# A change to a kernel

A Trainium2 kernel in raw Bass. Each change is traced through the code before it is run; then its result is given, and at the end why.

## The inputs

From the reference program:

~~~python
D_MODEL = 1024
BATCH = 1
SEQ = 512
DEPTH = 1
ROPE_THETA = 500000.0
EPS = 1e-6
Q_BLOCK = 128
NEG = -1e30
MLA_HEADS = 8
MLA_NOPE = 64
MLA_ROPE = 32
MLA_QK = MLA_NOPE + MLA_ROPE
MLA_V = 64
MLA_Q_LORA = 768
MLA_KV_LORA = 256
NSA_HEADS = 8
NSA_KV_GROUPS = 2
NSA_REP = NSA_HEADS // NSA_KV_GROUPS
NSA_HEAD = 64
NSA_ROT = NSA_HEAD // 4
CMP_LEN = 32
CMP_STRIDE = 16
CMP_HIDDEN = 256
SEL_LEN = 64
SEL_TOP = 8
SEL_Q_BLOCK = 64
WINDOW = 256
N_NSA_BRANCH = 3
FORCE_BONUS = 1e4
KV_W = NSA_KV_GROUPS * NSA_HEAD
N_BRANCH = 2
D_FF = -(-8 * D_MODEL // (3 * 256)) * 256
N_MOD = 6
IN_SIZES = (MLA_Q_LORA, MLA_KV_LORA, MLA_ROPE, NSA_HEADS * NSA_HEAD,
            KV_W, KV_W, KV_W, KV_W, KV_W, KV_W,
            NSA_HEADS * N_NSA_BRANCH, D_MODEL, D_MODEL)
D_IN = sum(IN_SIZES)
DEPTH_2 = 2
HEAD_DIM = 64
N_HEADS = D_MODEL // HEAD_DIM
N_HEADS_A = N_HEADS // 4
N_HEADS_B = N_HEADS // 4
N_HEADS_C = N_HEADS - N_HEADS_A - N_HEADS_B
WIDTH_A = N_HEADS_A * HEAD_DIM
def setup_inputs(seed=0):
    out = dict(first_inputs(seed))
    for name, value in second_inputs(seed + 1).items():
        if name != "x":
            out[name + "_2"] = value
    return out
def setup_inputs(seed=0):
    import zlib
    import numpy as np
    out = dict(_drawn_inputs(seed))
    spreads = {}
    factors = {'norm1_gain': 8.0,
     'mla_q_a_gain': 8.0,
     'mla_kv_a_gain': 8.0,
     'mla_q_gain': 8.0,
     'mla_k_gain': 8.0,
     'nsa_q_gain': 8.0,
     'nsa_kc_gain': 8.0,
     'nsa_ks_gain': 8.0,
     'nsa_kw_gain': 8.0,
     'cmp_pos_k': 8.0,
     'cmp_w1_k': 3.048,
     'cmp_w2_k': 3.172,
     'cmp_pos_v': 4.097,
     'norm2_gain': 7.092,
     'g_mix_2': 2.992,
     'lambda_k1_2': 4.108,
     'lambda_q2_2': 2.84,
     'g_diff_2': 42.848,
     'g_ffn_2': 7.945,
     'conv_b_2': 15.498,
     'g_final_2': 22.924}
    for name, (base, spread) in spreads.items():
        noise = np.random.default_rng([zlib.crc32(name.encode()), seed]).standard_normal(out[name].shape)
        drawn = base * np.exp(spread * noise) if base else spread * noise
        out[name] = __import__('jax').numpy.asarray(drawn.astype(out[name].dtype))
    for name, factor in factors.items():
        out[name] = (out[name] * factor).astype(out[name].dtype)
    return out
~~~

## The kernel

This version passes the check below. Parts that the changes do not touch are left out, as marked.

~~~python
import math
from contextlib import ExitStack
import numpy as np
import concourse.bass as bass
from concourse import mybir
D_MODEL, SEQ = 1024, 512
P = 128
KD = D_MODEL // P
TT = SEQ // P
LAYERS = 2
MLA_HEADS, MLA_NOPE, MLA_ROPE, MLA_V = 8, 64, 32, 64
MLA_QK = MLA_NOPE + MLA_ROPE
Q_LORA, KV_LORA = 768, 256
HEADS, GROUPS, HD = 8, 2, 64
REP = HEADS // GROUPS
ROT = HD // 4
# ... lines 17 to 21 left out
D_FF = 2816
FB = D_FF // P
SLAB, PIECE = 2048, 512
# ... lines 25 to 31 left out
DIFF = 32
N_IN, N_TAIL, N_QB, N_KVB, N_GATE, N_OM, N_ON, N_WOUT = 8, 2, 3, 1, 8, 2, 2, 4
N_UP, N_DOWN, N_IN2 = D_FF // 128, FB // 2, 12
# ... lines 35 to 38 left out
HALVED = N_UP - 4
OPERAND = {"M1": "A11", "M5": "S1", "M4": "A22", "M6": "S2", "M2": "A12", "M3": "S4", "M7": "S3"}
RING = 8
class Products:
    def __init__(self, n_slabs):
        self.order = []
# ... lines 45 to 53 left out
        self.at = {p: j for j, p in enumerate(self.order)}
        total = len(self.order)
        self.slot = [j % RING for j in range(total - 4)] + [4, 5, 6, 7]
        self.before, held = [], {}
        for j, slot in enumerate(self.slot):
            self.before.append(held.get(slot))
            held[slot] = j
        self.after = {before: j for j, before in enumerate(self.before) if before is not None}
        self.free = [max(held[0], held[1]), max(held[2], held[3])]
        self.done, self.pool_low, self.dve_low = [], [], []
        done = pool = vec = 0
        for what, _ in self.order:
            done += what != "M4"
            vec += OPERAND[what] in ("S1", "S4")
            pool += OPERAND[what] in ("A11", "S2", "A12", "S3")
            self.done.append(done)
# ... lines 70 to 92 stand in the diff
        return self.highs + 7 * n + SEVEN.index(what) + 1
    def low(self, n, what):
        if what in ("M5", "V", "M3"):
            order = ("M5", "V", "M3") if n else ("M5", "M3", "V")
            return self.dve_lows + 3 * n + order.index(what) + 1
        return self.pool_lows + 4 * n + {"M1": 1, "M6": 2, "M2": 3, "M7": 4}[what]
    def used(self, n, what):
        return self.done + 6 * n + SEVEN.index(what) + 1
    def gate_slab(self, n):
        return self.up + PLAIN + 2 * n
# ... lines 103 to 108 stand in the diff
                  ("conv_w", LAYERS * 3 * 2 * FB), ("conv_b", LAYERS * 2 * FB)):
# ... lines 110 to 128 left out
def build(nc, xT_d, slabs_d, ada_d, c_d, cols_d, rows_d, consts_d, strips_d, pos_d, cpos_d,
# ... lines 130 to 132 left out
    ds = bass.ds
    ctx = ExitStack()
    with ctx:
        def sb(name, shape, dt=f32):
            return ctx.enter_context(nc.sbuf_tensor(name, shape, dt))
        def sem(name):
            return ctx.enter_context(nc.semaphore(name))
        xT = sb("xT", [P, KD, SEQ])
        raw = sb("raw", [P, 2, SLAB])
        w_hi = sb("w_hi", [P, 2, SLAB], f32r)
        w_lo = sb("w_lo", [P, 2, SLAB], f32r)
        aux = sb("aux", [P, 2, D_MODEL])
# ... lines 145 to 160 left out
        def at(name, offset, shape, dt=f32):
            n = 4 * int(np.prod(shape[1:]))
            assert offset + n <= arena_size, (name, offset + n)
            return nc.alloc_sbuf_tensor_at(name, shape, dt, offset=arena_at + offset)
# ... lines 165 to 229 left out
        f_hi = at("f_hi", 0, [P, KD, SEQ], f32r)
        f_lo = at("f_lo", 16384, [P, KD, SEQ], f32r)
        a_hi = at("a_hi", 32768, [P, FB, SEQ], f32r)
        a_lo = at("a_lo", 77824, [P, FB, SEQ], f32r)
        u_hi = at("u_hi", 86016, [P, KD, SEQ], f32r)
# ... lines 235 to 248 left out
        z2 = at("z2", 32768, [P, 6, TT, 512])
        t4 = at("t4", 81920, [P, KD + 1, SEQ])
        T2 = at("T2", 0, [P, 16, SEQ])
        T2a = at("T2a", 57344, [P, 8, SEQ])
        T2b = aux[:].rearrange("p a (b s) -> p (a b) s", s=SEQ)
# ... lines 254 to 260 stand in the diff
        tok = stats[:, 248:252]
# ... lines 262 to 265 left out
        PS = ctx.enter_context(nc.psum_tensor("PS", [P, 8, 512], f32))
# ... lines 267 to 288 left out
        eps_c = small[:, 0:1]
# ... lines 290 to 298 left out
        slab_loaded = [sem("slab_loaded0"), sem("slab_loaded1")]
        hi_done, slab_split, slab_used = sem("hi_done"), sem("slab_split"), sem("slab_used")
# ... lines 301 to 304 left out
        x_ready, sq_ready, mean_ready, root_ready = sem("x_ready"), sem("sq_ready"), sem("mean_ready"), sem("root_ready")
        pair_ready, squares_folded = sem("pair_ready"), sem("squares_folded")
        part_ready, part_hi, part_low = sem("part_ready"), sem("part_hi"), sem("part_low")
        banks_drained, bank_done, bank_free = sem("banks_drained"), sem("bank_done"), sem("bank_free")
        rotated, lam_summed = sem("rotated"), sem("lam_summed")
# ... lines 310 to 316 stand in the diff
        angles_ready, trig_ready = sem("angles_ready"), sem("trig_ready")
# ... lines 318 to 334 left out
# ... lines 335 to 341 stand in the diff
# ... lines 342 to 346 left out
        w_summed, op_hi, op_pool_low, op_dve_low = sem("w_summed"), sem("op_hi"), sem("op_pool_low"), sem("op_dve_low")
        op_used, snapped = sem("op_used"), sem("snapped")
        c11_taken, c12_taken, c21_taken, c22_taken = (sem("c11_taken"), sem("c12_taken"), sem("c21_taken"),
# ... lines 350 to 355 stand in the diff
        F_HALVED = N_UP - HALVED
# ... lines 357 to 385 left out
        def gate_of(f):
            if f < PLAIN:
                half, b = f // 2 % 2, f % 2
# ... lines 389 to 394 stand in the diff
# ... lines 395 to 472 left out
        def _(pool):
# ... lines 474 to 499 left out
            def layer_low(layer, ct):
# ... lines 501 to 503 left out
                def low(n, what):
                    pool.wait_ge(op_hi, ct.high(n, what))
                    return nc.gpsimd.tensor_tensor(pair_ring(w_lo, ct, n, what), pair_operand(ct, n, what),
                                                   pair_ring(w_hi, ct, n, what).bitcast(f32), ALU.subtract)
# ... lines 508 to 518 left out
                for n in range(PAIRS):
# ... lines 520 to 530 left out
                    if n + 1 < PAIRS:
                        for what in ("M1", "M6", "M2"):
                            low(n + 1, what).then_inc(op_pool_low, 1)
                for a, b in ((0, 512), (512, 1024), (1024, 1536), (1536, 2048)):
                    pool.wait_ge(op_hi, ct.highs + 7 * PAIRS + (1 if b < 2048 else 2))
                    last = nc.gpsimd.tensor_tensor(w_lo[:, g, a:b], raw[:, g, a:b], w_hi[:, g, a:b].bitcast(f32),
                                                   ALU.subtract)
                last.then_inc(slab_split, 1)
# ... lines 539 to 544 stand in the diff
                    if name in ("S1", "S4"):
                        continue
                    if name == "A22":
                        pool.wait_ge(w_summed, 4 * n + 4)
                    pool.wait_ge(op_hi, j + 1)
# ... lines 550 to 555 left out
                def low(j):
                    pool.wait_ge(piece_hi, 4 * n + j + 1)
                    nc.gpsimd.tensor_tensor(w_lo[:, n, cuts[j]], raw[:, n, cuts[j]], w_hi[:, n, cuts[j]].bitcast(f32),
                                            ALU.subtract).then_inc(piece_split, 1)
# ... lines 560 to 634 left out
            for n in [mlp0] + [mlp0 + N_UP + N_DOWN + layer * PER_LAYER + first for layer in range(LAYERS)
                               for first in (0, N_IN2 + N_WOUT)]:
                run(at, n)
                at = n + 2
# ... lines 639 to 644 stand in the diff
                    whole_low(n + 2)
# ... lines 646 to 648 left out
                    pool.wait_ge(op_hi, len(PRODUCTS.order) + 2)
# ... lines 650 to 659 left out
            def __init__(self):
                self.meets = self.slab = self.drain = self.norms = self.bank = 0
                self.tile = self.value = self.map = self.pair = self.acopies = self.dcopies = 0
                self.turn = self.turn_a = self.turn_d = self.part = self.ffn = self.conv = 0
                self.x = self.free = self.pairs = self.roots = self.mixes = self.folds = 0
# ... lines 665 to 676 left out
        M_SLOTS, P_SLOTS, PT_SLOTS, P_PAIRS = 2, 4, 3, 8
# ... lines 678 to 823 left out
        def turn_split(src, hi, lo, n, gains=None):
# ... lines 825 to 833 left out
        def _(pe):
# ... lines 835 to 891 left out
            def squares_mean(t, bank):
                at_.folds += 1
# ... lines 894 to 927 stand in the diff
                wh, wl = slab_view(w_hi, slot, nk, n), slab_view(w_lo, slot, nk, n)
                steps = ([(k, b) for b in order for k in range(nk)] if order
# ... lines 930 to 1030 left out
            def gates():
# ... lines 1032 to 1036 left out
                for q in range(4):
                    pe.wait_ge(banks_drained, at_.drain + q + 1)
# ... lines 1039 to 1041 left out
            def early_pair(base, layer):
# ... lines 1043 to 1049 stand in the diff
            def up_pairs(layer):
                ct = COUNTS[layer]
                base, par = at_.slab, at_.slab % 2
                ready = part_waits()
# ... lines 1054 to 1430 left out
            for layer in range(LAYERS):
# ... lines 1432 to 1442 left out
                def head_turns(k):
                    if k == 2:
                        pe.wait_ge(banks_drained, drained5)
                    for n in {2: (0, 1), 3: (2, 3), 4: (4, 5), 5: (6,), 6: (7,)}.get(k, ()):
# ... lines 1447 to 1453 stand in the diff
# ... lines 1454 to 1506 left out
        def _(act):
# ... lines 1508 to 1525 left out
            def high_parts(t, hi, shift=None):
                for k in range(KD):
# ... lines 1528 to 1530 left out
                    else:
                        A(hi[:, k, :], t[:, k, :], ACT.Identity, bias=shift[:, k:k + 1]).then_inc(part_hi, 1)
                at_.part += KD
            def gained(t, hi, gain):
                A(small[:, 8:9], eps_c, ACT.Sqrt)
                for k in range(KD):
# ... lines 1537 to 1561 stand in the diff
                        act.wait_ge(turned, at_.turn + n + 1)
                    for dst, scale in acts:
                        A(dst, PS[0:w, n % 8, :], ACT.Copy, scale=scale).then_inc(turned_act, 1)
# ... lines 1565 to 1629 left out
            def take(c, bank0, n):
                act.wait_ge(slab_used, n)
                A(z[:, c, :, :], PS[:, bank0:bank0 + 4, :], ACT.Copy).then_inc(banks_drained, 1)
# ... lines 1633 to 1772 left out
            def early_parts(t, gain, third):
                A(small[:, 8:9], eps_c, ACT.Sqrt)
# ... lines 1775 to 1781 stand in the diff
                act.wait_ge(mean_ready, at_.norms)
                at_.roots += 1
                A(t[:, KD, :], PS[:, 4, :], ACT.Sqrt, bias=eps_c).then_inc(root_ready, 1)
# ... lines 1785 to 1878 left out
            def mlp(layer):
# ... lines 1880 to 1907 left out
                def high(n, what):
                    j = SEVEN.index(what)
                    if n == 0 and j < 4:
                        act.wait_ge(slab_used, ct.up + PLAIN - 1)
                    elif what == "M2":
                        act.wait_ge(slab_used, ct.gate_slab(n - 1) + 1)
                    else:
                        act.wait_ge(op_used, ct.used(n - 1, SEVEN[j + 3]) if j < 4 else ct.used(n, SEVEN[j - 4]))
                    name = OPERAND[what]
                    if name[0] == "S":
                        act.wait_ge(w_summed, ct.sums + 4 * n + {"S1": 2, "S2": 2, "S4": 3, "S3": 4}[name])
                    else:
                        act.wait_ge(slab_loaded[g], 16 * (ct.gate_slab(n) // 2) + 16)
                    A(pair_ring(w_hi, ct, n, what), pair_operand(ct, n, what), ACT.Copy).then_inc(op_hi, 1)
                def snap(n, what, dst):
                    act.wait_ge(op_used, ct.used(n, what))
                    A(dst, PS[:, 6 if what == "M5" else 4, 0:256], ACT.Copy).then_inc(snapped, 1)
# ... lines 1925 to 1990 left out
                for f in range(2, FB):
                    if f >= 4 and f % 2 == 0:
                        act.wait_ge(slab_used, ct.up + N_UP + f // 2 - 1)
# ... lines 1994 to 1996 left out
# ... lines 1997 to 2003 stand in the diff
# ... lines 2004 to 2043 left out
        def _(dve):
# ... lines 2045 to 2047 left out
            def then(_ins):
                dve.drain()
# ... lines 2050 to 2074 left out
            def banks(use):
                for b in range(8):
                    if b < 7:
                        dve.wait_ge(bank_done, at_.bank + b + 1)
                    else:
                        dve.wait_ge(slab_used, at_.slab)
                    use(b)
# ... lines 2082 to 2098 stand in the diff
                    last = V.tensor_tensor(into, PS[:, 5, :], t[:, k, :], ALU.add)
# ... lines 2100 to 2129 left out
                if folded:
                    fold(3, 6)
                    fold(4, 6)
# ... lines 2133 to 2138 stand in the diff
                                               scalar=0.0, op0=ALU.mult, op1=ALU.add, accum_out=tok[:, tt:tt + 1])
                        dve.drain()
# ... lines 2141 to 2149 stand in the diff
                        dve.wait_ge(turned, at_.turn + n + 1)
                    for dst, scale in dves:
                        V.tensor_scalar(dst, PS[0:w, n % 8, :], scale, None, ALU.mult).then_inc(turned_dve, 1)
# ... lines 2153 to 2540 left out
                def sums(n):
                    w = slab_blocks(n)
                    a11, a12, a21, a22 = (w[:, k:k + 4, f:f + 128] for f in (0, 128) for k in (0, 4))
                    s1, s2, s3, s4 = (sum_of(i, n) for i in (1, 2, 3, 4))
                    dve.wait_ge(slab_loaded[(HALVED0 + n) % 2], 16 * ((HALVED0 + n) // 2) + 16)
                    dve.drain()
                    then(V.tensor_tensor(s1, a21, a22, ALU.add).then_inc(w_summed, 1))
                    if n > 0:
                        dve.wait_ge(op_pool_low, PRODUCTS.pool_low[PRODUCTS.at["M6", n - 1]])
                    then(V.tensor_tensor(s2, s1, a11, ALU.subtract).then_inc(w_summed, 1))
                    V.tensor_tensor(s4, a12, s2, ALU.subtract).then_inc(w_summed, 1)
                    if n > 0:
                        dve.wait_ge(op_pool_low, PRODUCTS.pool_low[PRODUCTS.at["M7", n - 1]])
                    V.tensor_tensor(s3, a11, a21, ALU.subtract).then_inc(w_summed, 1)
                def low(what, n):
                    j = PRODUCTS.at[what, n]
                    dve.wait_ge(op_hi, j + 1)
                    V.tensor_tensor(ring_slot(w_lo, j), operand(j), ring_slot(w_hi, j).bitcast(f32), ALU.subtract
                                    ).then_inc(op_dve_low, 1)
                def used(what, n):
                    dve.wait_ge(op_used, PRODUCTS.done[PRODUCTS.at[what, n]])
# ... lines 2562 to 2620 left out
            def mlp(layer):
# ... lines 2622 to 2635 left out
                def product(f):
                    dve.wait_ge(silu_ready, ct.feats + f + 1)
                    V.tensor_tensor(a_all[:, f, :], gate_of(f)[2], tv, ALU.mult).then_inc(prod_ready, 1)
# ... lines 2639 to 2652 left out
                def low(n, what):
                    dve.wait_ge(op_hi, ct.high(n, what))
                    V.tensor_tensor(pair_ring(w_lo, ct, n, what), pair_operand(ct, n, what),
                                    pair_ring(w_hi, ct, n, what).bitcast(f32), ALU.subtract).then_inc(op_dve_low, 1)
                def take(n, what, bank, half, q, signal):
                    dve.wait_ge(op_used, ct.used(n, what))
                    if what == "M3":
                        dve.wait_ge(snapped, ct.snaps + 3 * n + 3)
                    to = g_all[:, n % 2, half, q:q + 256]
                    V.tensor_tensor(to, PS[:, bank, 0:256], to, ALU.add).then_inc(signal, 1)
# ... lines 2663 to 2717 left out
                residual(N_DOWN, t4 if following < LAYERS else t3, None,
                         col("mix", following * KD, KD) if following < LAYERS else None)
            mlp_halves()
# ... lines 2721 to 2730 stand in the diff
                        rotate(x[:, :, :, 0:half], x[:, :, :, half:2 * half], trig[:, 0, :, f1:f1 + 8:step],
                               trig[:, 1, :, f1:f1 + 8:step], rope_2, TT * n * half)
                    dve.drain().then_inc(rotated, 1)
                    if chunk == 3:
                        for i, (a, b) in enumerate((("lq1", "lk1"), ("lq2", "lk2"))):
                            then(V.tensor_tensor_reduce(out=lam_junk[:], in0=row(a, layer * DIFF, DIFF),
# ... lines 2737 to 2742 stand in the diff
                    _, _, _, dves = two_turns[n]
# ... lines 2744 to 2819 left out
    first = np.concatenate([qn, kc, vc, ks, vs, cq, ckv], 1)
# ... lines 2821 to 2830 left out
    for layer in range(LAYERS):
# ... lines 2832 to 2871 left out
    parts = {"ident": np.eye(P), "mean": np.full((P, P), 1.0 / D_MODEL),
             "freq": np.broadcast_to(freq, (P, N_FREQ)), "rowvalid": token >= ends[0],
             "cmask": np.where(ends <= token[:, :, None], 0.0, NEG).reshape(P, -1),
             "causal": np.where(dist >= 0, 0.0, NEG)}
    return np.concatenate([np.asarray(parts[n], np.float32) for n in CONSTS], 1)
~~~

## The check

Each version is built for the chip and then run in the instruction-level simulator with its race detector on. The run must end, and the outputs must be finite and agree with the reference within bounds. A version can fail by a data race, a semaphore race, a deadlock, NaN or inf, wrong values, a read of memory that it has not written, or a refusal by the build. The simulator fills memory that was never written with NaN and refuses most reads of bytes that still belong to an earlier tile.

## Change 1, to the kernel above

~~~diff
--- before.py
+++ after.py
@@ -70,23 +70,24 @@
             self.pool_low.append(pool)
             self.dve_low.append(vec)
 PRODUCTS = Products(HALVED)
-PAIRS, PLAIN = 8, 6
+PAIRS, PLAIN, IN_HALVED = 8, 6, 4
 SEVEN = ("M1", "M5", "M6", "M2", "M3", "M7", "M4")
 class PairCounts:
     def __init__(self, layer):
         self.up = (N_IN + N_TAIL + N_QB + N_KVB + N_GATE + N_OM + N_ON + N_WOUT + N_UP + N_DOWN
                    + layer * PER_LAYER + N_IN2 + N_WOUT)
-        self.sums = 4 * HALVED + 4 * PAIRS * layer
-        self.highs = len(PRODUCTS.order) + 2 + (7 * PAIRS + 2) * layer
-        self.pool_lows = PRODUCTS.pool_low[-1] + 4 * PAIRS * layer
-        self.dve_lows = PRODUCTS.dve_low[-1] + 1 + 3 * PAIRS * layer
-        self.done = PRODUCTS.done[-1] + 6 * PAIRS * layer
-        self.taken = HALVED + PAIRS * layer
-        self.snaps = 3 * HALVED + 3 * PAIRS * layer
+        inputs = IN_HALVED * (1 + layer)
+        self.sums = 4 * HALVED + 4 * PAIRS * layer + 4 * inputs
+        self.highs = len(PRODUCTS.order) + 2 + (7 * PAIRS + 2) * layer + 7 * inputs + 4 * (1 + layer)
+        self.pool_lows = PRODUCTS.pool_low[-1] + 4 * PAIRS * layer + 3 * inputs
+        self.dve_lows = PRODUCTS.dve_low[-1] + 1 + 3 * PAIRS * layer + 3 * inputs
+        self.done = PRODUCTS.done[-1] + 6 * PAIRS * layer + 5 * inputs
+        self.taken = HALVED + PAIRS * layer + inputs
+        self.snaps = 3 * HALVED + 3 * PAIRS * layer + 4 * inputs
         self.feats = FB * layer
         self.first = (PLAIN + PAIRS) * layer
         self.split_parts = FB * (1 + layer)
-        self.whole_hi = self.up + PLAIN - HALVED - 1 - layer
+        self.whole_hi = self.up + PLAIN - HALVED - 1 - layer - 10 * (1 + layer)
         self.parts = KD * 4 + 4 + (KD + 4) * layer
         self.slot = self.up % 2
     def high(self, n, what):
@@ -103,6 +104,33 @@
     def value_slab(self, n):
         return self.up + PLAIN + 2 * n + 1
 COUNTS = [PairCounts(layer) for layer in range(LAYERS)]
+IN_ORDER = ("M1", "M2", "M4", "M5", "M6", "M3", "M7")
+FORM = {"M4": 3, "M5": 2, "M6": 0, "M7": 1}
+class InputCounts:
+    def __init__(self, layer):
+        self.layer = layer
+        self.base = COUNTS[layer].up - N_IN2 - N_WOUT
+        self.slot = self.base % 2
+        self.highs = COUNTS[layer].highs - (7 * IN_HALVED + 4)
+        self.pool_lows = COUNTS[layer].pool_lows - 3 * IN_HALVED
+        self.dve_lows = COUNTS[layer].dve_lows - 3 * IN_HALVED
+        self.done = COUNTS[layer].done - 5 * IN_HALVED
+        self.snaps = COUNTS[layer].snaps - 4 * IN_HALVED
+        self.sums = COUNTS[layer].sums - 4 * IN_HALVED
+        self.taken = COUNTS[layer].taken - IN_HALVED
+    def slab(self, n, half):
+        return self.base + 2 + 2 * n + half
+    def high(self, n, what):
+        return self.highs + 7 * n + IN_ORDER.index(what) + 1
+    def low(self, n, what):
+        if what in ("M1", "M2", "M7"):
+            return self.pool_lows + 3 * n + ("M1", "M2", "M7").index(what) + 1
+        return self.dve_lows + 3 * n + ("M5", "M6", "M3").index(what) + 1
+    def used(self, n, what):
+        return self.done + 5 * n + ("M1", "M2", "M5", "M6", "M3").index(what) + 1
+    def snap(self, n, what):
+        return self.snaps + 4 * n + ("M1", "M4", "M5", "M6").index(what) + 1
+INPUTS = [InputCounts(layer) for layer in range(LAYERS)]
 COLS = {}
 for _name, _n in (("norm1", KD), ("norm2", KD), ("q_a", Q_LORA // P), ("kv_a", KV_LORA // P),
                   ("mix", LAYERS * KD), ("ffn", LAYERS * KD), ("final", KD), ("ada_b", N_ADA),
@@ -254,7 +282,13 @@
         ring_2 = at("ring_2", 81920, [P, 9, SEQ])
         ring_x = at("ring_x", 32768, [P, 4, SEQ])
         ring_y = at("ring_y", 116736, [P, 3, SEQ])
-        rope_2 = at("rope_2", 81920, [P, 4, 512])
+        rope_2 = at("rope_2", 114688, [P, 4, 512])
+        in_form = at("in_form", 65536, [P, KD, SEQ])
+        in_sums = [at(f"in_sum{i}", 49152 + 4096 * i, [P, 4, 256]) for i in range(4)]
+        ys_hi = [at(f"ys_hi{i}", 81920 + 8192 * i, [P, 4, 256], f32r) for i in range(4)]
+        ys_lo = [at(f"ys_lo{i}", 86016 + 8192 * i, [P, 4, 256], f32r) for i in range(4)]
+        in_s2, in_s3 = (aux[:, i, :].rearrange("p (k f) -> p k f", k=4) for i in (0, 1))
+        in_s4 = at("in_s4", 73728, [P, 4, 256])
         O2 = at("O2", 100352, [P, TT, D_MODEL])
         lam_junk = at("lam_junk", 120832, [P, DIFF])
         diag = at("diag", 116736, [P, P])
@@ -310,7 +344,7 @@
         diff_sq, diff_sum, diff_root, diff_ready = sem("diff_sq"), sem("diff_sum"), sem("diff_root"), sem("diff_ready")
         up_first, silu_ready, prod_ready = sem("up_first"), sem("silu_ready"), sem("prod_ready")
         gain_hi, gain_low = sem("gain_hi"), sem("gain_low")
-        tok_sum, tok_root, tok_inv = sem("tok_sum"), sem("tok_root"), sem("tok_inv")
+        tok_sum, tok_inv = sem("tok_sum"), sem("tok_inv")
         conv_started, conv_ready = sem("conv_started"), sem("conv_ready")
         heads_sq, heads_sum, heads_root = sem("heads_sq"), sem("heads_sum"), sem("heads_root")
         latents_sq, latents_sum, latents_root = sem("latents_sq"), sem("latents_sum"), sem("latents_root")
@@ -335,7 +369,7 @@
         mla_turned, mla_act, mla_dve = sem("mla_turned"), sem("mla_act"), sem("mla_dve")
         attended, combined = sem("attended"), sem("combined")
         lam_ready = sem("lam_ready")
-        early_hi, early_low, up_scaled = sem("early_hi"), sem("early_low"), sem("up_scaled")
+        up_scaled = sem("up_scaled")
         last_taken_act, last_taken_dve = sem("last_taken_act"), sem("last_taken_dve")
         turned = sem("turned")
         turned_act, turned_dve = sem("turned_act"), sem("turned_dve")
@@ -350,6 +384,8 @@
                                                       sem("c22_taken"))
         gates_silu, pair_done, b_hi_ready, b_low_ready = (sem("gates_silu"), sem("pair_done"), sem("b_hi_ready"),
                                                           sem("b_low_ready"))
+        in_formed, xt_sum, xt_pool, xt_hi = sem("in_formed"), sem("xt_sum"), sem("xt_pool"), sem("xt_hi")
+        xt_lo = sem("xt_lo")
         stored = sem("stored")
         UP0 = N_IN + N_TAIL + N_QB + N_KVB + N_GATE + N_OM + N_ON + N_WOUT
         HALVED0 = UP0 + N_UP - HALVED
@@ -389,6 +425,22 @@
                 return PS[:, 4 * half + b, :], PS[:, 4 * half + 2 + b, :], PS[:, 4 * half + b, :]
             n, b = divmod(f - PLAIN, 2)
             return g_all[:, n % 2, b, :], PS[:, b, :], PS[:, 2, :]
+        in_s1 = PS[:, 6:8, :].rearrange("p b (k f) -> p (b k) f", k=2)
+        def in_ring(t, ct, n, what):
+            slot = (2 * ct.slot + 7 * n + IN_ORDER.index(what)) % 4
+            return t[:, slot // 2, 1024 * (slot % 2):1024 * (slot % 2) + 1024].rearrange("p (k f) -> p k f", k=4)
+        def in_blocks(ct):
+            halves_ = [raw[:, slot, :].rearrange("p (k f) -> p k f", k=4) for slot in (ct.slot, 1 - ct.slot)]
+            return {f"A{r + 1}{c + 1}": halves_[c][:, :, 256 * r:256 * r + 256] for r in (0, 1) for c in (0, 1)}
+        def in_operand(ct, what):
+            name = OPERAND[what]
+            if name[0] == "S":
+                return {"S1": in_s1, "S2": in_s2, "S3": in_s3, "S4": in_s4[:]}[name]
+            return in_blocks(ct)[name]
+        def in_bank(n, what):
+            return {"M2": 4, "M4": 0, "M5": 1, "M3": 1}.get(what, 2 if n % 2 else 5)
+        def in_part(n, r, q, i):
+            return z2[:, 1 + n, 2 * q + i, 256 * r:256 * r + 256]
         def slab_blocks(n):
             return raw[:, (HALVED0 + n) % 2, :].rearrange("p (k f) -> p k f", k=KD)
         def halves_of(n):
@@ -539,6 +591,36 @@
                 own.skipped += 1
                 whole_low(ct.up + N_UP + 1, PIECE)
                 return ct.up + N_UP + 2
+            def input_low(ct):
+                def low(n, what):
+                    pool.wait_ge(op_hi, ct.high(n, what))
+                    return nc.gpsimd.tensor_tensor(in_ring(w_lo, ct, n, what), in_operand(ct, what),
+                                                   in_ring(w_hi, ct, n, what).bitcast(f32), ALU.subtract)
+                x3 = in_sums[FORM["M7"]]
+                pool.wait_ge(in_formed, KD * (ct.layer + 1))
+                nc.gpsimd.tensor_tensor(x3[:], in_form[:, 4:8, 256:512], in_form[:, 0:4, 256:512], ALU.subtract
+                                        ).then_inc(xt_pool, 1)
+                for n in range(IN_HALVED):
+                    low(n, "M1").then_inc(op_pool_low, 1)
+                    pool.wait_ge(w_summed, ct.sums + 4 * n + 4)
+                    pool.drain().then_inc(slab_split, 1)
+                    low(n, "M2").then_inc(op_pool_low, 1)
+                    low(n, "M4").then_inc(slab_split, 1)
+                    if n == 0:
+                        pool.wait_ge(xt_hi, 4 * ct.layer + 4)
+                        nc.gpsimd.tensor_tensor(ys_lo[FORM["M7"]][:], x3[:], ys_hi[FORM["M7"]][:].bitcast(f32),
+                                                ALU.subtract)
+                    low(n, "M7").then_inc(op_pool_low, 1)
+                for s in (0, 1):
+                    slot = (ct.slot + s) % 2
+                    for half in (0, 1):
+                        c = slice(1024 * half, 1024 * half + 1024)
+                        pool.wait_ge(op_hi, ct.highs + 7 * IN_HALVED + 2 * s + half + 1)
+                        last = nc.gpsimd.tensor_tensor(w_lo[:, slot, c], raw[:, slot, c], w_hi[:, slot, c].bitcast(f32),
+                                                       ALU.subtract)
+                    last.then_inc(slab_split, 1)
+                own.skipped += 2 * IN_HALVED + 2
+                return ct.base + N_IN2
             def halved_low():
                 for j, (what, n) in enumerate(PRODUCTS.order):
                     name = OPERAND[what]
@@ -639,6 +721,8 @@
                 for k in (n, n + 1):
                     split(k % 2, k, k // 2, piece=PIECE)
                 for layer, ct in enumerate(COUNTS):
+                    if n == INPUTS[layer].base:
+                        at = input_low(INPUTS[layer])
                     if n == ct.up:
                         at = layer_low(layer, ct)
                 if n == mlp0:
@@ -894,34 +978,78 @@
                 pe.wait_ge(squares_folded, at_.folds)
                 nc.tensor.matmul(PS[:, bank, :], mean_w, t[:, 7, :], start=True, stop=True).then_inc(mean_ready, 1)
                 at_.norms += 1
-            def input_tokens(hi, lo, n_chunks, t, inside):
-                low0 = KD * (at_.mixes)
+            def input_halves(ct, t, inside):
+                low0, base, layer = 2 * KD * ct.layer, at_.slab, ct.layer
                 def ready(k):
                     pe.wait_ge(gain_low, low0 + k + 1)
-                def between(k):
-                    if k == 1:
+                def first_banks(tt):
+                    pe.wait_ge(x_ready, at_.x + tt + 1)
+                def last_banks(tt):
+                    if tt == 0:
+                        pe.wait_ge(c11_taken, ct.taken + IN_HALVED)
+                    if tt == 1:
+                        pe.wait_ge(banks_drained, at_.drain + IN_HALVED)
+                def mean(k):
+                    if k == 3:
                         squares_mean(t, 4)
-                def drained(tt):
-                    pe.wait_ge(x_ready, at_.x + tt + 1)
-                def two(i, first, last=False):
-                    for par in (0, 1):
-                        if not first:
-                            pe.wait_ge(banks_drained, 2 * i + (at_.drain + par - 1))
-                        elif par:
-                            pe.wait_ge(tok_sum, at_.mixes + 1)
-                        for s in (0, 1):
-                            pe.wait_ge(slab_split, 4 * i + (at_.slab + 2 * par + s + 1))
-                            slab_tokens((at_.slab + s) % 2, hi, lo, 4 * s, 4, 512, 4 * par, 1, s == 0, s == 1,
-                                        ready if first and par == 0 else None,
-                                        drained if first and s == par == 0 else None,
-                                        between if first and s == 1 and par == 0 else
-                                        (lambda k: inside(4 * s + k)) if last and par else None)
-                two(0, True)
-                with pe.Fori(1, n_chunks // 2 - 1) as i:
-                    two(i, False)
-                two(n_chunks // 2 - 1, False, True)
-                at_.slab += 2 * n_chunks
-                at_.drain += n_chunks - 1
+                def product(n, what):
+                    if what == "M4":
+                        pe.wait_ge(slab_split, ct.slab(n, 1) + 1)
+                    elif what in ("M1", "M2", "M7"):
+                        pe.wait_ge(op_pool_low, ct.low(n, what))
+                    else:
+                        pe.wait_ge(op_dve_low, ct.low(n, what))
+                    if n == 0 and what in ("M4", "M5", "M6"):
+                        pe.wait_ge(xt_lo, 3 * layer + {"M4": 1, "M5": 2, "M6": 3}[what])
+                    if what == "M1" and n > 0:
+                        pe.wait_ge(banks_drained, at_.drain + n)
+                    if what == "M2":
+                        if n == 0:
+                            pe.wait_ge(tok_sum, layer + 1)
+                        else:
+                            pe.wait_ge(c11_taken, ct.taken + n)
+                    if what == "M4":
+                        if n == 0:
+                            pe.wait_ge(banks_drained, at_.drain + 1)
+                        else:
+                            pe.wait_ge(snapped, ct.snap(n - 1, "M4"))
+                    if what == "M5":
+                        if n == 0:
+                            pe.wait_ge(banks_drained, at_.drain + 1)
+                        else:
+                            pe.wait_ge(c12_taken, ct.taken + n)
+                    if what in ("M6", "M3", "M7"):
+                        pe.wait_ge(snapped, ct.snap(n, {"M6": "M1", "M3": "M5", "M7": "M6"}[what]))
+                    bank, first = in_bank(n, what), what in ("M1", "M2", "M4", "M5")
+                    wh, wl = in_ring(w_hi, ct, n, what), in_ring(w_lo, ct, n, what)
+                    for i in (0, 1):
+                        out = PS[:, bank, 256 * i:256 * i + 256]
+                        for k in range(4):
+                            ts = slice(128 * i, 128 * i + 128)
+                            if what in FORM:
+                                xh, xl = ys_hi[FORM[what]][:, k, ts], ys_lo[FORM[what]][:, k, ts]
+                            else:
+                                k0, q0 = {"M1": (0, 0), "M2": (4, 0), "M3": (4, 256)}[what]
+                                ts = slice(q0 + 128 * i, q0 + 128 * i + 128)
+                                xh, xl = f_hi[:, k0 + k, ts], f_lo[:, k0 + k, ts]
+                            nc.tensor.matmul(out, xh, wh[:, k, :], start=first and i == k == 0, stop=False,
+                                             skip_group_check=True)
+                            nc.tensor.matmul(out, xh, wl[:, k, :], start=False, stop=False, skip_group_check=True)
+                            last = nc.tensor.matmul(out, xl, wh[:, k, :], start=False, stop=k == 3, skip_group_check=True)
+                    last.then_inc(slab_used if what in ("M4", "M7") else op_used, 1)
+                for s in (0, 1):
+                    pe.wait_ge(slab_split, base + s + 1)
+                    slab_tokens((base + s) % 2, f_hi, f_lo, 4 * s, 4, 512, 0, 1, s == 0, s == 1, ready,
+                                first_banks if s == 0 else None, mean if s == 0 else None)
+                for n in range(IN_HALVED):
+                    for what in IN_ORDER:
+                        product(n, what)
+                for s in (0, 1):
+                    pe.wait_ge(slab_split, base + N_IN2 - 1 + s)
+                    slab_tokens((base + s) % 2, f_hi, f_lo, 4 * s, 4, 512, 4, 1, s == 0, s == 1, None,
+                                last_banks if s == 0 else None, lambda k: inside(4 * s + k))
+                at_.slab += N_IN2
+                at_.drain += 1 + IN_HALVED
                 at_.mixes += 1
             def slab_features(slot, nk, n, hi_k, lo_k, bank_of, start, stop, ready=None, bank_ready=None,
                               order=None, banks_signal=False, after=None, first_signal=None):
@@ -1043,7 +1171,7 @@
                 def bank_free_of(b):
                     pe.wait_ge(x_ready, at_.x + b + 1)
                 feature_slab_fill(base % 2, 0, base, u_hi, u_lo,
-                                  lambda k: pe.wait_ge(early_low, KD * layer + k + 1), up_first, bank_free_of)
+                                  lambda k: pe.wait_ge(gain_low, KD * (2 * layer + 1) + k + 1), up_first, bank_free_of)
                 squares_mean(t3, 4)
                 at_.x += KD
                 feature_slab_fill((base + 1) % 2, 1, base + 1, u_hi, u_lo, None, up_first)
@@ -1447,7 +1575,7 @@
                         if n > 3:
                             two_turned(n - 3)
                         two_transpose(n, n % 4)
-                input_tokens(f_hi, f_lo, 6, t4, head_turns)
+                input_halves(INPUTS[layer], t4, head_turns)
                 at_.x += KD
                 at_.turn += len(two_turns)
                 at_.turn_a, at_.turn_d = a0 + counts[-1][0], d0 + counts[-1][1]
@@ -1537,25 +1665,82 @@
                     act.wait_ge(x_ready, at_.x + k + 1)
                     A(PS[:, 5, :] if k == 5 else t[:, k, :], xT[:, k, :], ACT.Square).then_inc(sq_ready, 1)
                     A(hi[:, k, :], xT[:, k, :], ACT.Copy, scale=gain[:, k:k + 1]).then_inc(gain_hi, 1)
+                for k in range(KD):
+                    A(in_form[:, k, :], xT[:, k, :], ACT.Copy, scale=gain[:, k:k + 1]).then_inc(in_formed, 1)
                 at_.x += KD
                 at_.norms += 1
                 at_.mixes += 1
+            def input_halves(ct):
+                layer = ct.layer
+                def form_high(what, ready, n):
+                    act.wait_ge(ready, n)
+                    A(ys_hi[FORM[what]][:], in_sums[FORM[what]][:], ACT.Copy).then_inc(xt_hi, 1)
+                def high(n, what):
+                    name = OPERAND[what]
+                    if name[0] == "S":
+                        act.wait_ge(w_summed, ct.sums + 4 * n + {"S1": 1, "S2": 2, "S4": 3, "S3": 4}[name])
+                    else:
+                        m = ct.slab(n, 0 if name == "A11" else 1)
+                        act.wait_ge(slab_loaded[m % 2], 16 * (m // 2) + 16)
+                    A(in_ring(w_hi, ct, n, what), in_operand(ct, what), ACT.Copy).then_inc(op_hi, 1)
+                def last_high(s, half):
+                    m, c = ct.base + N_IN2 - 2 + s, slice(1024 * half, 1024 * half + 1024)
+                    act.wait_ge(slab_loaded[m % 2], 16 * (m // 2) + 16)
+                    A(w_hi[:, m % 2, c], raw[:, m % 2, c], ACT.Copy).then_inc(op_hi, 1)
+                def snap(n, what, r, q):
+                    for i in (0, 1):
+                        last = A(in_part(n, r, q, i), PS[:, in_bank(n, what), 256 * i:256 * i + 256], ACT.Copy,
+                                 scale=tok[:, 2 * q + i:2 * q + i + 1])
+                    last.then_inc(snapped, 1)
+                form_high("M4", xt_sum, 3 * layer + 3)
+                form_high("M5", xt_sum, 3 * layer + 3)
                 act.wait_ge(tok_sum, at_.mixes)
-                A(tok, tok, ACT.Sqrt, bias=eps_c).then_inc(tok_root, 1)
-            def evacuate_one(dst, c, bank0):
+                A(tok, tok, ACT.Sqrt, bias=eps_c).then_inc(root_ready, 1)
+                act.wait_ge(slab_used, ct.base + 1)
+                high(0, "M1")
+                high(0, "M2")
+                form_high("M6", xt_sum, 3 * layer + 3)
+                form_high("M7", xt_pool, layer + 1)
+                act.wait_ge(slab_used, ct.base + 2)
+                high(0, "M4")
+                act.wait_ge(tok_inv, at_.mixes)
                 for tt in range(TT):
-                    last = A(dst(c, tt), PS[:, bank0 + tt, :], ACT.Copy, scale=tok[:, tt:tt + 1])
+                    last = A(z2[:, 0, tt, :], PS[:, tt, :], ACT.Copy, scale=tok[:, tt:tt + 1])
                 last.then_inc(banks_drained, 1)
-            def evacuate(dst, n_chunks):
-                act.wait_ge(tok_inv, at_.mixes)
-                with act.Fori(0, n_chunks // 2) as i:
-                    for par in (0, 1):
-                        act.wait_ge(slab_used, 4 * i + (at_.slab + 2 * par + 2))
-                        evacuate_one(dst, 2 * i + par, 4 * par)
-                if n_chunks % 2:
-                    act.wait_ge(slab_used, at_.slab + 2 * n_chunks)
-                    evacuate_one(dst, n_chunks - 1, 0)
-                at_.slab += 2 * n_chunks
+                high(0, "M5")
+                for n in range(IN_HALVED):
+                    final = n == IN_HALVED - 1
+                    act.wait_ge(op_used, ct.used(n, "M1"))
+                    snap(n, "M1", 0, 0)
+                    high(n, "M6")
+                    act.wait_ge(op_used, ct.used(n, "M2"))
+                    high(n, "M3")
+                    act.wait_ge(slab_used, ct.slab(n, 0) + 1)
+                    snap(n, "M4", 1, 0)
+                    high(n, "M7")
+                    act.wait_ge(op_used, ct.used(n, "M5"))
+                    snap(n, "M5", 1, 1)
+                    if final:
+                        last_high(0, 0)
+                    else:
+                        high(n + 1, "M1")
+                    act.wait_ge(op_used, ct.used(n, "M6"))
+                    snap(n, "M6", 0, 1)
+                    if final:
+                        last_high(0, 1)
+                    else:
+                        high(n + 1, "M2")
+                    act.wait_ge(op_used, ct.used(n, "M3"))
+                    if final:
+                        last_high(1, 0)
+                    else:
+                        high(n + 1, "M4")
+                    act.wait_ge(slab_used, ct.slab(n, 1) + 1)
+                    if final:
+                        last_high(1, 1)
+                    else:
+                        high(n + 1, "M5")
+                at_.slab += N_IN2 - 2
             def turn(items):
                 for n, (_, w, acts, _) in enumerate(items):
                     if acts:
@@ -1775,7 +1960,7 @@
                 for k in range(KD):
                     act.wait_ge(x_ready, at_.x + k + 1)
                     A(PS[:, 5, :] if k == 5 else t[:, k, :], xT[:, k, :], ACT.Square).then_inc(sq_ready, 1)
-                    A(u_hi[:, k, :], xT[:, k, :], ACT.Copy, scale=gain[:, k:k + 1]).then_inc(early_hi, 1)
+                    A(u_hi[:, k, :], xT[:, k, :], ACT.Copy, scale=gain[:, k:k + 1]).then_inc(gain_hi, 1)
                 at_.x += KD
                 at_.norms += 1
                 whole_high(third)
@@ -1997,7 +2182,7 @@
             act.dma_start(strip2[:], strips_d[1]).then_inc(strip_loaded, 16)
             for layer in range(LAYERS):
                 gained(t4, f_hi, col("mix", layer * KD, KD))
-                evacuate(lambda c, tt: z2[:, ds(c, 1), tt, :], 5)
+                input_halves(INPUTS[layer])
                 act.wait_ge(lam_summed, layer + 1)
                 A(small[:, 4:6], small[:, 4:6], ACT.Exp).then_inc(lam_ready, 1)
                 turn0 = at_.turn
@@ -2082,17 +2267,17 @@
                 at_.bank += 7
             def residual(n, t, factor=None, gained=None, early=None, layer=None):
                 at_.slab += n
-                low0 = KD * at_.mixes
+                low0 = 2 * KD * at_.mixes
                 def gained_low(k):
                     dve.wait_ge(gain_hi, low0 + k + 1)
                     V.scalar_tensor_tensor(out=f_lo[:, k, :], in0=xT[:, k, :], scalar=gained[:, k:k + 1],
                                            in1=f_hi[:, k, :].bitcast(f32), op0=ALU.mult, op1=ALU.subtract
                                            ).then_inc(gain_low, 1)
                 def early_part(k):
-                    dve.wait_ge(early_hi, KD * layer + k + 1)
+                    dve.wait_ge(gain_hi, KD * (2 * layer + 1) + k + 1)
                     V.scalar_tensor_tensor(out=u_lo[:, k, :], in0=xT[:, k, :], scalar=early[:, k:k + 1],
                                            in1=u_hi[:, k, :].bitcast(f32), op0=ALU.mult, op1=ALU.subtract
-                                           ).then_inc(early_low, 1)
+                                           ).then_inc(gain_low, 1)
                 folded = gained is not None or early is not None
                 def fold(k, n, into=PS[:, 5, :]):
                     dve.wait_ge(sq_ready, KD * at_.norms + n)
@@ -2133,6 +2318,19 @@
                     fold(6, 7)
                     fold(7, 8, t[:, 7, :]).then_inc(squares_folded, 1)
                 if gained is not None:
+                    b11, b12, b21, b22 = (in_form[:, k:k + 4, q:q + 256] for k in (0, 4) for q in (0, 256))
+                    x2, _, x1, x4 = in_sums
+                    def form_low(what):
+                        V.tensor_tensor(ys_lo[FORM[what]][:], in_sums[FORM[what]][:], ys_hi[FORM[what]][:].bitcast(f32),
+                                        ALU.subtract).then_inc(xt_lo, 1)
+                    dve.wait_ge(in_formed, KD * (at_.mixes + 1))
+                    then(V.tensor_tensor(x1[:], b12, b11, ALU.subtract).then_inc(xt_sum, 1))
+                    then(V.tensor_tensor(x2[:], b22, x1[:], ALU.subtract).then_inc(xt_sum, 1))
+                    V.tensor_tensor(x4[:], b21, x2[:], ALU.subtract).then_inc(xt_sum, 1)
+                    dve.wait_ge(xt_hi, 4 * at_.mixes + 1)
+                    form_low("M4")
+                    dve.wait_ge(xt_hi, 4 * at_.mixes + 2)
+                    form_low("M5")
                     dve.wait_ge(mean_ready, at_.norms + 1)
                     for tt in range(TT):
                         V.tensor_tensor_reduce(out=diag[:], in0=PS[:, 4, 128 * tt:128 * tt + 128], in1=ident, scale=1.0,
@@ -2141,9 +2339,12 @@
                     dve.drain().then_inc(tok_sum, 1)
                     at_.norms += 1
                     at_.mixes += 1
-                    dve.wait_ge(tok_root, at_.mixes)
+                    at_.roots += 1
+                    dve.wait_ge(root_ready, at_.roots)
                     V.reciprocal(tok, tok)
                     dve.drain().then_inc(tok_inv, 1)
+                    dve.wait_ge(xt_hi, 4 * at_.mixes - 1)
+                    form_low("M6")
             def turn(items):
                 for n, (_, w, _, dves) in enumerate(items):
                     if dves:
@@ -2721,10 +2922,10 @@
             for layer in range(LAYERS):
                 at_.slab += N_IN2
                 drained = N_IN // 2 + 1 + N_GATE + 5 * layer
-                for chunk, parts in enumerate((((0, 8, DIFF), (256, 8, DIFF)), ((256, 4, HD),), ((0, 4, HD),),
-                                               ((0, 8, HD),), ((0, 8, HD),))):
-                    dve.wait_ge(banks_drained, drained + chunk + 1)
-                    for a, n, d in parts:
+                ct = INPUTS[layer]
+                chunk_parts = (((0, 8, DIFF), (256, 8, DIFF)), ((256, 4, HD),), ((0, 4, HD),), ((0, 8, HD),), ((0, 8, HD),))
+                def rope(chunk):
+                    for a, n, d in chunk_parts[chunk]:
                         x = z2[:, chunk, :, a:a + n * d].rearrange("p t (h d) -> p t h d", d=d)
                         half, step = d // 8, (2 if d == DIFF else 1)
                         f1 = MLA_ROPE // 2
@@ -2737,6 +2938,55 @@
                                                         in1=row(b, layer * DIFF, DIFF), scale=1.0, scalar=0.0,
                                                         op0=ALU.mult, op1=ALU.add, accum_out=small[:, 4 + i:5 + i]))
                         dve.drain().then_inc(lam_summed, 1)
+                def sums(n, last):
+                    blocks = in_blocks(ct)
+                    if last:
+                        if n > 0:
+                            dve.wait_ge(op_pool_low, ct.low(n - 1, "M7"))
+                        V.tensor_tensor(in_s3, blocks["A11"], blocks["A21"], ALU.subtract).then_inc(w_summed, 1)
+                        return
+                    for m in (ct.slab(n, 0), ct.slab(n, 1)):
+                        dve.wait_ge(slab_loaded[m % 2], 16 * (m // 2) + 16)
+                    dve.drain()
+                    then(V.tensor_tensor(in_s1, blocks["A21"], blocks["A22"], ALU.add).then_inc(w_summed, 1))
+                    then(V.tensor_tensor(in_s2, in_s1, blocks["A11"], ALU.subtract).then_inc(w_summed, 1))
+                    if n == 0:
+                        dve.wait_ge(xt_pool, layer + 1)
+                    V.tensor_tensor(in_s4[:], blocks["A12"], in_s2, ALU.subtract).then_inc(w_summed, 1)
+                def low(n, what):
+                    dve.wait_ge(op_hi, ct.high(n, what))
+                    V.tensor_tensor(in_ring(w_lo, ct, n, what), in_operand(ct, what),
+                                    in_ring(w_hi, ct, n, what).bitcast(f32), ALU.subtract).then_inc(op_dve_low, 1)
+                def take(n, what, r, q):
+                    for i in (0, 1):
+                        to = in_part(n, r, q, i)
+                        last = V.scalar_tensor_tensor(out=to, in0=PS[:, in_bank(n, what), 256 * i:256 * i + 256],
+                                                      scalar=tok[:, 2 * q + i:2 * q + i + 1], in1=to, op0=ALU.mult,
+                                                      op1=ALU.add)
+                    return last
+                sums(0, False)
+                sums(0, True)
+                for n in range(IN_HALVED):
+                    low(n, "M5")
+                    if n == 0:
+                        dve.wait_ge(banks_drained, drained + 1)
+                    rope(n)
+                    low(n, "M6")
+                    dve.wait_ge(op_used, ct.used(n, "M2"))
+                    dve.wait_ge(snapped, ct.snap(n, "M1"))
+                    take(n, "M2", 0, 0).then_inc(c11_taken, 1)
+                    low(n, "M3")
+                    if n + 1 < IN_HALVED:
+                        sums(n + 1, False)
+                        sums(n + 1, True)
+                    dve.wait_ge(op_used, ct.used(n, "M3"))
+                    dve.wait_ge(snapped, ct.snap(n, "M6"))
+                    take(n, "M3", 0, 1).then_inc(c12_taken, 1)
+                    dve.wait_ge(slab_used, ct.slab(n, 1) + 1)
+                    take(n, "M7", 1, 1).then_inc(c22_taken, 1)
+                    take(n, "M7", 1, 0).then_inc(c21_taken, 1)
+                    dve.drain().then_inc(banks_drained, 1)
+                rope(IN_HALVED)
                 counts = turned_counts(two_turns)
                 turn0 = at_.turn
                 def two_taken(n):
~~~

### Trace

1. Hunks in order.
   - `PairCounts`: thresholds grow by `inputs = 4*(1+layer)`. `IN_HALVED`, `IN_ORDER`, `FORM` and `InputCounts` are added.
   - Arena: `rope_2` moves to 114688. `in_form` (65536), `in_sums` (49152), `ys_hi`/`ys_lo` (81920 to 114688), `in_s2`/`in_s3` (aux) and `in_s4` (73728) are added.
   - Semaphores: `tok_root`, `early_hi` and `early_low` go. `in_formed`, `xt_sum`, `xt_pool`, `xt_hi` and `xt_lo` come.
   - Helpers: `in_s1` is PSUM banks 6 and 7. `in_ring` has four slots.
   - Pool: `input_low`. PE: `input_halves` replaces `input_tokens`.
   - Act: `in_form` copies, and `input_halves` replaces `evacuate`. `gain_hi` replaces `early_hi`.
   - DVE: the X sums and lows, then per-n `sums`, `low`, `take`, `rope`.

2. Algebra. The blocks are b11=(k0,q0), b12=(k0,q256), b21=(k4,q0), b22=(k4,q256). x1=b12-b11, x2=b22-x1, x4=b21-x2, and Pool gives x3=b22-b12. With S1=A21+A22, S2=S1-A11, S3=A11-A21, S4=A12-S2, this is the seven-product form with M4 negated. Part (1,0) is M4 plus (M1+M6+M7), part (1,1) is M5 plus the same, part (0,1) is (M1+M6)+(M5+M3), and (0,0) is M1+M2. All four are right. `FORM` agrees with `x2, _, x1, x4 = in_sums`.

3. Accumulation. `start=first and i == k == 0` clears the bank's bits once. Columns 256:512 then find clear bits and overwrite, as the Trainium skill's PSUM page states for a bank-wide clear. M6, M7 and M3 add to set bits.

4. Counts for layer 0. `op_hi` takes 28 products plus 4 halves, matching `7 * inputs + 4 * (1 + layer)`. `op_pool_low` takes M1, M2, M7 for each n (12). `op_dve_low` takes M5, M6, M3 (12). `op_used` takes 20, `snapped` 16, `w_summed` 16. `slab_split` takes 2+8+2=12=`N_IN2`. `banks_drained` takes one from Act and four from DVE, and PE adds `1 + IN_HALVED` = 5. The merged `gain_low` uses 16*layer for the mix and 16*layer+8 for the early part. The effect of `own.skipped` on `whole_hi` rests on lines left out.

5. Could a ring slot be overwritten early? Relative slots are M1 0, M2 1, M4 2, M5 3, M6 0, M3 1, M7 2, next M1 3. Act's high M6 follows `used(n, "M1")`, M3 follows M2, M7 follows slab(n,0)+1 (M4), next M1 follows M5, next M2 follows M6, next M4 follows M3, and next M5 follows M7's `slab_used`. At n=3 the four `last_high` calls reuse products 24 to 27 (M5, M6, M3, M7), each after its own wait. No overwrite is early.

6. Arena. z2[2] and z2[3] cover `in_sums`. `snap(1, "M1")` waits for an `op_used` that PE issues after M6 and M7 of n=0, which waited for `xt_lo` 3 and Pool's M7 low, so the sums are already read. `in_s4` lies on the second half of `in_form`. Pool's x3 reads that half, and `dve.wait_ge(xt_pool, layer + 1)` precedes the write. `ys_lo[1]` (94208 to 98304) covers t4[7], which PE reads for the mean. Pool writes it after `xt_hi` 4, which Act raises only after `tok_sum`. `lam_junk` falls in `rope_2`'s last plane, but both are DVE with a drain between. Other users of `ring_y` are left out.

7. PSUM banks 4, 5, 2, 1, 0. M2 at n=0 waits for `tok_sum`, after DVE has read bank 4. M1 alternates 5, 2, 5, 2, and n=2 waits for `banks_drained` at drain+2, which includes the DVE take of n=0. M5 waits for `c12_taken`, M4 for its predecessor's snap. The last pass takes bank 5 after drain+4, which covers n=2. These are ordered.

8. PSUM banks 6 and 7 hold `in_s1`. DVE runs `then(V.tensor_tensor(in_s1, ...).then_inc(w_summed, 1))`, then `V.tensor_tensor(in_s2, in_s1, blocks["A11"], ALU.subtract).then_inc(w_summed, 1)`, which reads both banks. Act's `high(n, "M5")` also reads both banks. Does it wait until the S2 read is over? Its threshold comes from `{"S1": 1, "S2": 2, "S4": 3, "S3": 4}[name]`, so it needs only `sums + 4n + 1`, the S1 write. The pair code's table says `"S1": 2`.

9. Can an earlier wait on Act order it? At n=0, Act passes `tok_inv`, copies four banks into z2[0], and issues `high(0, "M5")`. DVE raises `tok_inv` before it runs `form_low("M6")` and `sums(0, False)`. Nothing Act has waited for depends on S2. `high(0, "M4")` checks only `slab_loaded`. At n=0 to 1, Act passes `slab_used` of M7(0), which depends on sums of n=0 only. The highs M1, M2 and M4 of n=1 wait for loads. No chain reaches S2 of n=1.

10. Do they meet in time? After `tok_inv` DVE has a 1024-element low and a 1024-element S1, about 1.2 µs each, before S2. Act has four 512-element copies, roughly 2.3 µs, then waits for S1. Once both are near that point, the S1 increment releases Act just as DVE goes from its drain into S2. Both then stream banks 6 and 7 over all partitions. The Trainium skill's page "PSUM — Partial Sum Buffer" says two engines on one bank and quadrant collide, reads against reads included, with wrong data for the readers. DVE's `low(n, "M5")` is safe from Act, since it waits for `op_hi`.

11. Remaining places. The next `in_s1` write follows `low(n, "M5")`, so Act has finished reading. `in_s2` and `in_s4` are rewritten after the lows of M6 and M3, and `in_s3` waits for Pool's M7 low. `in_s2` takes one PSUM and one SBUF input, which is legal. Pool never touches `in_s1`, since its M1, M2, M4 and M7 operands are raw or aux. For deadlock, DVE's `low(0, "M5")` needs Act, which needs S1 and `tok_inv`, both issued earlier by DVE. PE's mean at k==3 needs `squares_folded`, which depends only on Act and DVE work already released. No cycle appears.

12. Weighing. Arithmetic, counts, ring and arena hold on the printed lines. The one open pair is Act's copy of `in_s1` against DVE's read for `in_s2` on banks 6 and 7, which no wait separates and which timing tends to align. The forecast is a PSUM bank conflict at the first halved input chunk. The remaining doubt is whether the detector counts two reads.

Verdict before the run: it fails with a data race (chance of passing: 27 in 100).

### Result

The version failed with a data race.

~~~text
PsumBankConflict: PSUM bank conflict (core 0): DVE READ(PS) and the earlier Activation READ(PS) both use PSUM bank 6, partitions 0-31, and nothing orders them: the earlier instruction is Activation instruction #640 and engine DVE is only synchronized with Activation instructions through #633.
Prior Instruction I-16713 : ACT Activation wait:S[w_summed]>=73 out=[dt.float32r@w_hi_set+1024:[[4096, 128], [1, 1024]]] in=[dt.float32@PS_set+3072:[[4096, 128], [1, 1024]], 0, 1, 0] func=ActivationFunctionType.Copy  update:S[op_hi]++1
Current Instruction I-20762 : DVE TensorTensor out=[dt.float32@aux_set:[[2048, 128], [1, 1024]]] in=[dt.float32@PS_set+3072:[[4096, 128], [1, 1024]], dt.float32@raw_set+2048:[[4096, 128], [512, 4], [1, 256]]] op=AluOpType.subtract  update:S[w_summed]++1
~~~

## Trying a fix

Step 8 found this. `w_summed>=73` is 72 + 1: layer 0, n=0, so Activation #640 waits for S1 only. DVE's S2 subtraction then reads the same bank 6 unordered. The repair must make Act wait for S2's increment, as the pair code's `"S1": 2` does.

~~~diff
--- before.py
+++ after.py
@@ -1679,5 +1679,5 @@
                     name = OPERAND[what]
                     if name[0] == "S":
-                        act.wait_ge(w_summed, ct.sums + 4 * n + {"S1": 1, "S2": 2, "S4": 3, "S3": 4}[name])
+                        act.wait_ge(w_summed, ct.sums + 4 * n + {"S1": 2, "S2": 2, "S4": 3, "S3": 4}[name])
                     else:
                         m = ct.slab(n, 0 if name == "A11" else 1)
~~~

S2's increment fires after its read of `in_s1`, so Act's copy follows that read for every n and both layers. DVE issues S2 before `low(n, "M5")`, the only DVE step there that needs this copy, so the later wait closes no cycle. No count or space changes. The main risk is a second fault hidden behind the first, in the arena or in the left-out loads and `own.skipped` handling. Chance of passing: 77 in 100.

The patched version passed the check.

The pass confirms that threshold 2 clears the reported conflict and that no second fault shows in the check; the patched version was not run on a chip. It cures the fault and gives up any overlap of Act's copy with S2. The forecast calls `low(n, "M5")` "the only DVE step there that needs this copy". That is false: `low(n, "M6")` waits for a later `op_hi` count. Both follow S2, so the conclusion holds. The forecast's "must" is too strong: a DVE wait before S2 on the `op_hi` count of the M5 copy would order the two reads as well.

## Why change 1 failed

The deciding rule is on the Trainium skill's page "PSUM — Partial Sum Buffer": two engines on one bank and quadrant must be ordered, reads included. Before the change, the input projection formed no weight sums, so it had no `in_s1` for Act and DVE to read.

On a chip. That page measured ScalarE-read with VectorE-read collisions on trn2 giving status 1004 and mostly wrong data, so a chip run whose reads overlap would be harmed; this kernel on a chip is not run.

The trace in hindsight. Steps 8 and 9 decided it, and both hold: the threshold after the S1 write, and no other chain from S2 to Act. The doubt in step 12, "whether the detector counts two reads", is settled: it does. Step 10's overlap in time is likely, not measured. The effect of `own.skipped` in step 4 and the other `ring_y` users in step 6 rested on left-out lines; the patched version's pass shows no fault there in the simulator.

To carry over. When a change lets two engines use one PSUM bank and quadrant, check that each pair of their accesses there is ordered, in either direction. The producer's own later reads count too, not only its write.
